# A change to a kernel

A Trainium2 kernel in Tile. Each change is traced through the code before it is run; then its result is given, and at the end why.

## The inputs

From the reference program:

~~~python
D_MODEL = 1024
BATCH = 1
SEQ = 256
DEPTH = 2
HEAD_DIM = 64
N_MIXERS = 2
DSW_GROUPS = ((128, 1), (512, 4), (2048, 16))
DSW_N_GROUPS = len(DSW_GROUPS)
DSW_HEADS_PER_GROUP = D_MODEL // (2 * HEAD_DIM)
DSW_HEADS = DSW_N_GROUPS * DSW_HEADS_PER_GROUP
DSW_OUT_WIDTH = DSW_HEADS_PER_GROUP * HEAD_DIM
MOBA_HEADS = D_MODEL // HEAD_DIM
MOBA_BLOCK = 256
MOBA_TOPK = 3
MOBA_Q_CHUNK = 32
D_FF = 4 * D_MODEL
REL_BUCKETS = 32
REL_MAX_DISTANCE = 2048
BIAS_HEADS = max(DSW_HEADS, MOBA_HEADS)
N_A_LAYERS = (DEPTH + 1) // 2
N_B_LAYERS = DEPTH // 2
EPS = 1e-6
NEG = -1e30
SCALE = HEAD_DIM ** -0.5
N_META = 16
N_Q_HEADS = 8
N_KV_HEADS = 2
GROUP = N_Q_HEADS // N_KV_HEADS
ATTN_WIDTH = N_Q_HEADS * HEAD_DIM
KV_WIDTH = N_KV_HEADS * HEAD_DIM
WINDOW = 128
BLOCK = 128
CONV_CH = D_MODEL // 2
CONV_WIDTH = 31
N_BUCKETS = 32
MAX_DISTANCE = 128
D_FF_2 = 2816
N_EXPERTS = 8
TOP_K = 2
D_EXPERT = 1408
N_DENSE = (DEPTH + 1) // 2
N_MOE = DEPTH // 2
ALPHA = (2 * DEPTH) ** 0.25
def setup_inputs(seed=0):
    out = dict(first_inputs(seed))
    for name, value in second_inputs(seed + 1).items():
        if name != "x":
            out[name + "_2"] = value
    return out
def setup_inputs(seed=0):
    import zlib
    import numpy as np
    out = dict(_drawn_inputs(seed))
    spreads = {}
    factors = {'norm_mix': 3.956,
     'a_q_gain': 8.0,
     'a_k_gain': 8.0,
     'b_q_gain': 8.0,
     'b_k_gain': 8.0,
     'conv_b_2': 4.421,
     'conv_ln_g_2': 6.049,
     'conv_ln_b_2': 8.0,
     'sinks_2': 8.0,
     'rel_bias_2': 2.677}
    for name, (base, spread) in spreads.items():
        noise = np.random.default_rng([zlib.crc32(name.encode()), seed]).standard_normal(out[name].shape)
        drawn = base * np.exp(spread * noise) if base else spread * noise
        out[name] = __import__('jax').numpy.asarray(drawn.astype(out[name].dtype))
    for name, factor in factors.items():
        out[name] = (out[name] * factor).astype(out[name].dtype)
    return out
~~~

## The kernel

This version passes the check below. Parts that the changes do not touch are left out, as marked.

~~~python
import math
from contextlib import ExitStack
import numpy as np
import concourse.bass as bass
import concourse.tile as tile
from concourse import mybir
from concourse._compat import with_exitstack
from concourse.masks import make_identity
import concourse._compat as _compat
def _warn_once_fixed(msg, *args, **kwargs):
    kwargs.pop("level", None)
    pass
_compat.warn_once_per_call_stack = _warn_once_fixed
_compat.log.warn_once_per_call_stack = _warn_once_fixed
try:
    import concourse.bass as _b
    _b.log.warn_once_per_call_stack = _warn_once_fixed
except Exception:
    pass
F = mybir.dt.float32
FR = mybir.dt.float32r
BF = mybir.dt.bfloat16
I32 = mybir.dt.int32
U32 = mybir.dt.uint32
AF = mybir.ActivationFunctionType
OP = mybir.AluOpType
AX = mybir.AxisListType
D = 1024
S = 256
M = 16
L = M + S
HD = 64
NEG = -1e30
ALPHA = 4 ** 0.25
KF = 0.703952253
KT = 4
CW = 512
PT = 2
RAWB = 5
RAWB2 = 3
HB = 5
SUMLAG = 5
RLAG = 3
SLACK = -2.0
CLAG = 4
VL = 383
RATE = 2
NLAG = 4
AHEAD = -1.0
# ... lines 50 to 55 stand in the diff
ER = (1, 1)
LS2 = 1
def _bucket(d, most):
    n = np.maximum(d, 0)
    nf = np.maximum(n, 1).astype(np.float32)
    large = 16 + (np.log(nf / np.float32(16)) / np.float32(math.log(most / 16))
                  * np.float32(16)).astype(np.int32)
    return np.where(n < 16, n, np.minimum(large, 31))
def distance_tables():
    d = 255 - np.arange(VL)
    def hot(dist, most, ok):
        t = np.zeros((33, len(dist)), np.float32)
        i = np.arange(len(dist))
        t[_bucket(dist, most)[ok], i[ok]] = 1.0
        t[32, ~ok] = 1.0
        return t
    dm = 271 - np.arange(271)
    dd = 15 - np.arange(31)
    return np.concatenate([
        hot(d, 2048, (d >= 0) & (d <= 128)),
        hot(d, 2048, (d >= 0) & (d % 4 == 0)),
        hot(d, 2048, (d >= 0) & (d % 16 == 0)),
        hot(d, 2048, d >= 0),
        hot(d, 128, (d >= 0) & (d < 128)),
        hot(dm, 128, dm >= 0),
        hot(dd, 128, dd >= 0),
    ], axis=1)
class Metered:
    def __init__(self, engine, cost):
        self.engine, self.cost, self.time = engine, cost, 0.0
    def __getattr__(self, name):
        f = getattr(self.engine, name)
        def call(*a, **k):
            self.time += self.cost(name, a, k)
            return f(*a, **k)
        return call
def _elements(t):
    return int(np.prod(t.shape[1:]))
def _product_cost(name, a, k):
    moving = k["rhs"] if "rhs" in k else a[1]
    return _elements(moving) * (4 if moving.dtype == F else 1) / 2400
def _vector_cost(name, a, k):
    ts = [t for t in list(a) + list(k.values()) if hasattr(t, "shape")]
    return max(0.2, (0.13 if name == "scalar_tensor_tensor" else 0.08) + max(map(_elements, ts)) / 960)
class Weights:
    def __init__(self, nc, vector, tensor, pool, parts):
        self.nc, self.vector, self.tensor, self.parts = nc, vector, tensor, parts
        self.dma, self.due = 0.0, {}
        self.rings = [(pool, RAWB, [])]
        self.plan, self.raw, self.hl = [], {}, {}
        self.loaded = self.split = self.piece = self.used = self.live = 0
    def add(self, w, rows, c0, cols, width=CW, whole=False):
        for c in range(c0, c0 + cols, width):
            cw = min(width, c0 + cols - c)
            kg = KT * CW // width
            for k in range(0, rows // 128, kg):
                self.plan.append((w, k, min(kg, rows // 128 - k), c, cw, whole))
    def free(self, i):
        return self.used > i if self.plan[i][5] else self.split > i
    def load(self):
        while self.loaded < len(self.plan):
            ring = [r for r in self.rings if len(r[2]) < r[1] or self.free(r[2][-r[1]])]
            if not ring:
                return
            pool, bufs, held = ring[-1]
            w, k, kt, c, cw, _ = self.plan[self.loaded]
            t = pool.tile([128, KT * CW], F, name="raw", bufs=bufs)
            t = t[:, :kt * cw].rearrange("p (k c) -> p k c", c=cw)
            v = w.rearrange("(k p) c -> p k c", p=128)[:, k:k + kt, c:c + cw]
            self.nc.sync.dma_start(t, v)
            self.dma = max(self.dma, self.tensor.time) + kt * cw / 700
            self.due[self.loaded] = self.dma + 2
            self.raw[self.loaded] = t
            held.append(self.loaded)
            self.loaded += 1
    def step(self):
        self.load()
        i = self.split
        if i >= self.loaded or (self.live >= HB and not self.plan[i][5]):
            return False
# ... lines 136 to 150 left out
        self.vector.tensor_tensor(lo, r, hi.bitcast(F), op=OP.subtract)
# ... lines 152 to 179 left out
def two_stacks_kernel(ctx: ExitStack, tc: tile.TileContext, tables,
# ... lines 181 to 192 left out
    psum = ctx.enter_context(tc.tile_pool(name="psum", bufs=1, space=bass.MemoryType.PSUM))
# ... lines 194 to 247 left out
    def since(*key, lag=1):
        return key in marks and clock[0] - marks[key] >= lag
# ... lines 250 to 287 left out
    def later(f, n=1):
        pend.append((clock[0] + n, f))
# ... lines 290 to 292 left out
    def every(g, n=1):
        later(lambda: next(g, "end") == "end" or every(g, n), n)
# ... lines 295 to 305 left out
    def wstat_rows(w, rows, X, ready, evac):
        nk = rows // 128
        acc = [psum.tile([128, 512], F, name="acc", bufs=4) for _ in range(4)]
# ... lines 309 to 323 left out
    def wstat(w, rows, c0, cols, X, n, evac, nt=1, fine=0):
        nk = rows // 128
        for c in range(c0, c0 + cols, CW):
            acc = {}
            for k in range(0, nk, KT):
                kt, cw, ws = weights[0].get(w, k, c)
                sub = 1 if (c - c0) // CW < fine else kt
                for j0 in range(0, kt, sub):
                    for m in range(cw // 128):
                        if k + j0 == 0:
                            acc[m] = psum.tile([128, 512], F, name="acc", bufs=4)
# ... lines 335 to 344 left out
    def xstat(w, rows, c, X, toks, evac, nt=1):
        acc = {}
        nk = rows // 128
        for k in range(0, nk, KT):
            kt, cw, ws = weights[0].get(w, k, c)
            for tt in range(toks):
                if k == 0:
                    acc[tt] = psum.tile([128, 512], F, name="acc", bufs=4)
                o = acc[tt][:, :cw]
                ts = slice(tt * 128, tt * 128 + 128)
                for j in range(kt):
                    xh, xl = X(k + j)
                    hi, lo = ws[j]
                    T.matmul(o, lhsT=xh[:, ts], rhs=hi, start=(k + j == 0), stop=False)
                    T.matmul(o, lhsT=xh[:, ts], rhs=lo, start=False, stop=False)
                    T.matmul(o, lhsT=xl[:, ts], rhs=hi, start=False, stop=(k + j == nk - 1))
                    if toks == 1 and j == 1 and kt > 2:
                        tick(nt)
                if k + kt == nk:
                    evac(tt, o)
                if tt == toks - 1:
                    weights[0].done()
                tick(nt)
    ident = consts.tile([128, 128], F, name="ident")
    make_identity(nc, ident)
    h = state.tile([128, 8, L], F, name="h")
    pool = ctx.enter_context(ExitStack())
    p1 = pool.enter_context(tc.tile_pool(name="p1", bufs=1))
    xin = p1.tile([128, 2, 1536], F, name="v")[:, :, :D]
    for t in range(2):
        nc.sync.dma_start(xin[:, t], x[0, t * 128:t * 128 + 128])
    pa, pg = (p1.tile([128, 512], F, name="zn", bufs=3)[:n, :128] for n in (32, 4))
    A.dma_start(pa[0:16], norm_mix.rearrange("l (k p) -> (l k) p", p=128))
    A.dma_start(pa[16:32], norm_ffn.rearrange("l (k p) -> (l k) p", p=128))
    W.load()
    for i, gn in enumerate((a_q_gain, a_k_gain, b_q_gain, b_k_gain)):
        A.dma_start(pg[i:i + 1].rearrange("o (s d) -> o s d", s=2),
                    bass.AP(tensor=gn.tensor, offset=gn.offset, ap=[[64, 1], [0, 2], [1, 64]]))
    rel1 = consts.tile([33, 24], F, name="rel1")
    G.dma_start(rel1[0:32], rel_bias)
    rel2 = consts.tile([33, 8], F, name="rel2")
    G.dma_start(rel2[0:32], rel_bias_2)
    iot = consts.tile([128, 128], F, name="iot")
    G.iota(iot, pattern=[[1, 128]], base=0, channel_multiplier=0, allow_small_or_imprecise_dtypes=True)
    before = consts.tile([128, 128], BF, name="before")
    G.memset(before, 1.0)
    G.affine_select(before, before, pattern=[[1, 128]], compare_op=OP.is_gt, fill=0.0, base=0, channel_multiplier=-1)
    ones = consts.tile([128, 128], BF, name="ones")
    G.memset(ones, 1.0)
    identr = consts.tile([128, 128], FR, name="identr")
    onesd = consts.tile([128, 128], F, name="onesd")
    onesc = consts.tile([128, 128], F, name="onesc")
    par = consts.tile([128, 36], F, name="par")
    def turn_rows(src, o, n):
        p = psum.tile([128, 512], F, name="st", bufs=3)
        T.transpose(p[:, :n], src, ident[:n, :n])
        V.tensor_copy(par[:, o:o + n], p[:, :n])
    def first_consts():
        V.memset(rel1[32:33], NEG)
        V.memset(rel2[32:33], NEG)
        V.memset(onesd, 1.0 / D)
        V.memset(onesc, 1.0 / 512)
        V.tensor_copy(identr, ident)
        turn_rows(pg, 32, 4)
    scr = {}
    Lg0 = p1.tile([128, 8, 3, 384], F, name="Lg")
    hots = [(rel1, 0, 8, 0, VL), (rel1, 8, 8, VL, VL), (rel1, 16, 8, 2 * VL, VL), (rel1, 0, 16, 3 * VL, VL),
            (rel2, 0, 8, 4 * VL, VL), (rel2, 0, 8, 5 * VL, 271), (rel2, 0, 8, 5 * VL + 271, 31)]
    nc.sync.dma_start(Lg0[:33, 0:5, 2, :VL], tables[:, :5 * VL].rearrange("p (i n) -> p i n", n=VL))
    for i in (5, 6):
        nc.sync.dma_start(Lg0[:33, i, 2, :hots[i][4]], tables[:, hots[i][3]:hots[i][3] + hots[i][4]])
    mt = p1.tile([128, 4, S], F, name="Ohi").rearrange("p k t -> p (k t)")[:M]
    scratch = p1.tile([128, 4, S], F, name="Olo").rearrange("p k t -> p (k t)")
    pb = scratch[:104, 0:128]
    dwr = scratch[:124, 128:384].rearrange("p (l c) -> p l c", l=2)
    rt = scratch[:, 384:448].rearrange("p (k e) -> p k e", k=8)
    parb = consts.tile([128, 104 + 248], F, name="parb")
    sinkb = consts.tile([128, 16], F, name="sinkb")
    rg = consts.tile([128, 8, 9], F, name="rg")
    rsum = consts.tile([128, 2, 8], F, name="rsum")
    for i, (a, n) in enumerate(((emb_ln_g, 8), (emb_ln_b, 8), (ln1_g, 16), (ln1_b, 16), (ln2_g, 16), (ln2_b, 16))):
        r0 = (0, 8, 16, 32, 48, 64)[i]
        v = a.rearrange("(k p) -> k p", p=128) if i < 2 else a.rearrange("l (k p) -> (l k) p", p=128)
        nc.sync.dma_start(pb[r0:r0 + n], v)
    for i, a in enumerate((conv_b, conv_ln_g, conv_ln_b)):
        nc.sync.dma_start(pb[80 + 8 * i:88 + 8 * i], a.rearrange("l (k p) -> (l k) p", p=128))
    for l in range(2):
        nc.sync.dma_start(dwr[:, l], conv_dw[l].rearrange("j (k p) -> (j k) p", p=128))
    nc.sync.dma_start(sinkb, bass.AP(tensor=sinks.tensor, offset=sinks.offset, ap=[[0, 128], [1, 16]]))
# ... lines 434 to 444 stand in the diff
            if i < 3:
                mark("bias", i)
                G.dma_start(Lg0[:, :, i, 0:128], skew(i, 0, 8, 128, 128))
                G.dma_start(Lg0[:, :, i, 128:384], skew(i, 0, 8, 0, 256))
            yield
    def skew(i, h0, nh, off, n, rows=128):
        a = scr[i][:]
        w = a.ap[0][0]
        return bass.AP(tensor=a.tensor, offset=a.offset + h0 * w + off, ap=[[1, rows], [w, nh], [1, n]])
    Lm = consts.tile([128, 17], F, name="Lm")
    def meta_bias():
        a = scr[6][:]
        w = a.ap[0][0]
        for g in range(2):
            for pr in range(2):
                r0, h0 = 64 * g + 32 * pr, 4 * g + pr
                G.dma_start(Lm[r0:r0 + 32, 1:17], bass.AP(
                    tensor=a.tensor, offset=a.offset + h0 * w, ap=[[2 * w, 2], [1, 16], [1, 16]]))
                G.dma_start(Lm[r0:r0 + 32, 0:1], bass.AP(
# ... lines 464 to 470 stand in the diff
        V.tensor_copy(parb, p[:, :352])
        yield
        V.memset(rg[:, :, 8:9], 1.0 / D)
        V.tensor_tensor(rg[:, :, 0:8], rt, parb[:, 24:32, None].to_broadcast([128, 8, 8]), op=OP.mult)
        V.tensor_tensor(rt, rt, parb[:, 40:48, None].to_broadcast([128, 8, 8]), op=OP.mult)
# ... lines 476 to 486 stand in the diff
        mark("setup")
        yield
    def temp(n):
        return work.tile([128, L], F, name="tmp", bufs=6)[:, :n]
    def split_into(hi, lo, src):
        A.activation(hi, src, AF.Copy)
        V.tensor_tensor(lo, src, hi.bitcast(F), op=OP.subtract)
    def rsqrt_steps(xt, y, a):
        V.tensor_scalar(y.bitcast(I32), xt.bitcast(I32), -0.5, float(0x5f1ffff9), op0=OP.mult, op1=OP.add)
        s, c = -1.0, 2.38924456
        for i in range(3):
            V.tensor_tensor(a, y, y, op=OP.mult)
            yield
            V.scalar_tensor_tensor(a, a, s, xt, op0=OP.mult, op1=OP.mult)
            yield
            V.scalar_tensor_tensor(y, a, c, y, op0=OP.add, op1=OP.mult)
            yield
            s, c = -0.5 * KF * KF, 1.5
    def rsqrt(xt, y, a):
        for _ in rsqrt_steps(xt, y, a):
            pass
    def falling(a):
        d = [list(i) for i in a.ap]
        st, n = d[-1]
        return bass.AP(tensor=a.tensor, offset=a.offset + st * (n - 1), ap=d[:-1] + [[-st, n]])
    flip = [0]
    def copy_out(o, i):
        flip[0] ^= 1
        if flip[0]:
            A.activation(o, i, AF.Copy)
        else:
            V.tensor_copy(o, i)
    def new_x():
        return (state.tile([128, 8, L + 2], FR, name="xhi"), state.tile([128, 8, L + 2], FR, name="xlo"))
    def sel_x(xt, a, b):
        return lambda k: (xt[0][:, k, a:b], xt[1][:, k, a:b])
    class Rms:
        def __init__(self, g0):
            self.g0 = g0
            self.x = new_x()
            self.sum = state.tile([128, L], F, name="sum2")[:, :S]
        def add(self, k):
            self.take(k)
            self.square(k)
        def take(self, k):
            g = par[:, self.g0 + k:self.g0 + k + 1]
            hk = h[:, k, M:]
            hi, lo = self.x[0][:, k, M:L], self.x[1][:, k, M:L]
            A.activation(hi, hk, AF.Copy, scale=g)
            V.scalar_tensor_tensor(lo, hk, g, hi.bitcast(F), op0=OP.mult, op1=OP.subtract)
        def square(self, k):
            hk = h[:, k, M:]
            if k == 0:
                A.activation(self.sum, hk, AF.Square)
            else:
                sq = temp(S)
                A.activation(sq, hk, AF.Square)
                V.tensor_tensor(self.sum, self.sum, sq, op=OP.add)
        def end(self):
            p = psum.tile([128, 512], F, name="st", bufs=3)
            T.matmul(p[:, :S], lhsT=onesd, rhs=self.sum, start=True, stop=True)
            self.ms = state.tile([128, L], F, name="sum1")[:, :S]
            V.tensor_scalar(self.ms, p[:, :S], 1e-6, None, op0=OP.add)
        def token_major(self):
            p = psum.tile([128, 512], F, name="st", bufs=3)
            for t in range(2):
                T.transpose(p[:, t * 128:t * 128 + 128], self.ms[:, t * 128:t * 128 + 128], ident)
            xt = work.tile([128, 2], F, name="msxt", bufs=1)
            V.tensor_copy(xt, p.rearrange("p (t c) -> p t c", c=128)[:, 0:2, 0])
            self.e = work.tile([128, 2], F, name="mse", bufs=1)
            V.tensor_scalar(self.e, xt, 1e-6, None, op0=OP.mult)
            y = work.tile([128, 2], F, name="msy", bufs=1)
            rsqrt(xt, y, work.tile([128, 2], F, name="msa", bufs=1))
            self.r = work.tile([128, 2], F, name="msr", bufs=1)
            V.tensor_scalar(self.r, y, KF, None, op0=OP.mult)
        def squared(self):
            y, a = (state.tile([128, L], F, name=nm)[:, :S] for nm in ("rstd", "sum2"))
            yield from rsqrt_steps(self.ms, y, a)
            self.r2 = state.tile([128, L], F, name="mean")[:, :S]
            V.scalar_tensor_tensor(self.r2, y, KF * KF, y, op0=OP.mult, op1=OP.mult)
    def centre(beta, c0):
# ... lines 568 to 575 left out
        p = psum.tile([128, 512], F, name="st", bufs=3)
# ... lines 577 to 585 left out
    class Norm:
# ... lines 587 to 595 left out
        def evac(self, m, acc):
            assert since("centred", lag=0)
# ... lines 598 to 602 left out
        def add(self, k):
# ... lines 604 to 606 left out
            A.activation(hi, hk, AF.Copy, scale=g)
            V.scalar_tensor_tensor(lo, hk, g, hi.bitcast(F), op0=OP.mult, op1=OP.subtract)
            later(lambda: self.sums(k), SUMLAG)
        def sums(self, k):
            hk = self.hk(k)
            if k == 0:
                self.s1, self.s2 = (state.tile([128, L], F, name=nm)[:, :self.n] for nm in ("sum1", "sum2"))
                A.activation(self.s2, hk, AF.Square)
            else:
                sq = temp(self.n)
                A.activation(sq, hk, AF.Square)
                V.tensor_tensor(self.s1, h[:, 0, self.c0:] if k == 1 else self.s1, hk, op=OP.add)
                V.tensor_tensor(self.s2, self.s2, sq, op=OP.add)
        def end(self):
            n = self.n
            p = psum.tile([128, 512], F, name="st", bufs=3)
            T.matmul(p[:, :n], lhsT=onesd, rhs=self.s1, start=True, stop=True)
            q = psum.tile([128, 512], F, name="st", bufs=3)
            T.matmul(q[:, :n], lhsT=onesd, rhs=self.s2, start=True, stop=True)
            self.mean = state.tile([128, L], F, name="mean")[:, :n]
            self.y = state.tile([128, L], F, name="rstd")[:, :n]
            msq = temp(n)
            A.activation(msq, p[:, :n], AF.Square)
            A.activation(self.mean, p[:, :n], AF.Copy)
            v = temp(n)
            V.scalar_tensor_tensor(v, q[:, :n], 1e-5, msq, op0=OP.add, op1=OP.subtract)
            rsqrt(v, self.y, temp(n))
            mark("norm")
        def fix(self, raw, n, o=None, p=128):
            t = temp(n)[:p]
            V.scalar_tensor_tensor(t, self.mean[:p], raw[:, n:n + 1], raw[:, :n], op0=OP.mult, op1=OP.subtract)
            o = t if o is None else o
            V.scalar_tensor_tensor(o, t, -KF, self.y[:p], op0=OP.mult, op1=OP.mult)
            return o, raw[:, n + 1:n + 2]
        def normalise(self, x2):
            g, b = [self.col(self.g0, k) for k in range(8)], [self.col(self.b0, k) for k in range(8)]
            for s in range(10):
                if s < 8:
                    hk = self.hk(s)
                    V.tensor_tensor(hk, hk, self.mean, op=OP.subtract)
                    V.scalar_tensor_tensor(hk, hk, KF, self.y, op0=OP.mult, op1=OP.mult)
                k = s - 1
                if 0 <= k < 8:
                    hk = self.hk(k)
                    if x2:
                        A.activation(x2[0][:, k, self.c0:], hk, AF.Identity, scale=g[k], bias=b[k])
                    A.activation(hk, hk, AF.Identity, scale=g[k], bias=b[k])
                k = s - 2
                if k >= 0 and x2:
                    V.tensor_tensor(x2[1][:, k, self.c0:], self.hk(k), x2[0][:, k, self.c0:].bitcast(F),
                                    op=OP.subtract)
                yield
    class LastNorm(Norm):
        def __init__(self, c0, g0, b0):
            self.c0, self.n, self.g0, self.b0 = c0, L - c0, g0, b0
            self.sums = psum.tile([128, 512], F, name="o", bufs=1)
            self.turned = {}
        def add(self, k):
            if k == 7:
                steps[0] = 0
            sq = temp(S)
            A.activation(sq, self.hk(k), AF.Square)
            later(lambda: self.turn(k, sq), 1 + k // 4)
        def turn(self, k, sq):
            j = k // 4
            halves = [slice(128 * t, 128 * t + 128) for t in range(2)]
            for t, ts in enumerate(halves):
                c = 16 * t
                T.matmul(self.sums[:, c:c + 9], lhsT=self.hk(k)[:, ts], rhs=rg[:, k], start=(k + t == 0),
                         stop=(k == 7), skip_group_check=True)
                T.matmul(self.sums[:, c + 9:c + 10], lhsT=sq[:, ts], rhs=onesd[:, 0:1], start=False, stop=(k == 7),
                         skip_group_check=True)
            for t, ts in enumerate(halves):
                if (j, t) not in self.turned:
                    nm, bufs = ("acc", 4) if j else ("st", 3)
                    self.turned[j, t] = psum.tile([128, 512], F, name=nm, bufs=bufs)
                T.transpose(self.turned[j, t][:, k % 4 * 128:k % 4 * 128 + 128], self.hk(k)[:, ts], ident)
    def first_layer(l, rms, pool):
        marks.clear()
        nG, nH = (3, 8) if l == 0 else (1, 16)
# ... lines 687 to 698 stand in the diff
            A.dma_start(Lg[:, :, 0, 0:128], skew(3, 0, 16, 128, 128))
            A.dma_start(Lg[:, :, 0, 128:384], skew(3, 0, 16, 0, 256))
        later(rms.end, RLAG + 1)
        later(rms.token_major, RLAG + 2)
        Xf = sel_x(rms.x, M, L)
        mx = pool.tile([128, nH, 2, nG], F, name="mx")
        nmx = pool.tile([128, nH, 2], F, name="nmx")
        den = pool.tile([128, nH, 2], F, name="den")
        rden = pool.tile([128, nH, 2], F, name="rden")
        gs = pool.tile([128, 2], F, name="gs")
        def gains():
            for i, sc in ((0, 0.125), (1, 1.0)):
                V.tensor_scalar(gs[:, i:i + 1], par[:, 32 + 2 * l + i:33 + 2 * l + i], sc * KF, None, op0=OP.mult)
        later(gains, 2)
        halves = ((0, slice(0, 128)), (1, slice(128, 384)))
        ob = {}
        def qk(g, i, dst):
            ss = work.tile([128, 2, 8], F, name="ss", bufs=2)
            y = work.tile([128, 2, 8], F, name="qy", bufs=2)
            accs = []
            def evac(tt, acc):
                accs.append(acc)
                sq = pool.tile([128, 512], F, name="zn", bufs=3)
                A.activation(sq, acc, AF.Square)
                later(lambda: V.tensor_reduce(ss[:, tt], sq.rearrange("p (h d) -> p h d", d=64), AX.X, OP.add))
                if tt == 1:
                    later(norm, 2)
            def norm():
                V.scalar_tensor_tensor(ss, ss, 1.0 / 64, rms.e[:, :, None].to_broadcast([128, 2, 8]),
                                       op0=OP.mult, op1=OP.add)
                rsqrt(ss, y, work.tile([128, 2, 8], F, name="qa", bufs=1))
                for t in range(2):
                    zn = pool.tile([128, 512], F, name="zn", bufs=3)
                    V.tensor_tensor(zn.rearrange("p (h d) -> p h d", d=64),
                                    accs[t].rearrange("p (h d) -> p h d", d=64),
                                    y[:, t, :, None].to_broadcast([128, 8, 64]), op=OP.mult)
                    later(lambda t=t, zn=zn: turn(t, zn), 2 + t)
            def turn(tt, zn):
                p = psum.tile([128, 512], F, name="st", bufs=3)
                for b in range(4):
                    T.transpose(p[:, b * 128:b * 128 + 128], zn[:, b * 128:b * 128 + 128], ident)
                o = dst[:, :, tt * 128:tt * 128 + 128]
                A.activation(o if i else falling(o), p.rearrange("p (i t) -> p i t", i=4), AF.Copy,
                             scale=gs[:, i:i + 1])
                mark("qk", g, i, tt)
            return evac
        def vv(c):
            def evac(tt, acc):
                A.activation(v[:, tt, c:c + 512], acc, AF.Copy, scale=rms.r[:, tt:tt + 1])
                mark("v", c, tt)
            return evac
        qks, sp, O = {}, {}, []
        def scored(u):
            return since("bias", u[0] if l == 0 else 3) and all(since("qk", u[0], i, t) for i in range(2) for t in range(2))
        def score(u):
            g, i = u
            q, k = qks[g]
            hp = slice(64 * (i % 2), 64 * (i % 2) + 64)
            j = i % 8 // 2
            sp[u] = p = psum.tile([128, 512], F, name="st", bufs=3)
            T.matmul(p[:, 0:128], lhsT=q[hp, j, 0:128], rhs=k[hp, j, 0:128], start=True, stop=True)
            T.matmul(p[:, 128:384], lhsT=q[hp, j, 128:256], rhs=k[hp, j, 0:256], start=True, stop=True)
        def biased(u):
            g, i = u
            g = g if l == 0 else 0
            p = sp.pop(u)
            for t, c in halves:
                V.tensor_tensor_reduce(Lg[:, i, g, c], p[:, c], Lg[:, i, g, c], 1.0, -3.0e38, OP.add, OP.max,
                                       mx[:, i, t, g:g + 1])
            if g == nG - 1:
                V.tensor_reduce(nmx[:, i], mx[:, i], AX.X, OP.max, negate=True)
            mark("s", i, g)
        def exps(i):
            for t, c in halves:
                A.activation(Lg[:, i, :, c], Lg[:, i, :, c], AF.Exp, bias=nmx[:, i, t:t + 1],
                             accum_out=den[:, i, t:t + 1])
        def shares(i):
            V.reciprocal(rden[:, i], den[:, i])
            for t, c in halves:
                V.tensor_scalar(Lg[:, i, :, c], Lg[:, i, :, c], rden[:, i, t:t + 1], None, op0=OP.mult)
            mark("p", i)
        def turns(u):
            i, g = u
            sp["t", u] = p = psum.tile([128, 512], F, name="st", bufs=3)
            for b in range(3):
                T.transpose(p[:, b * 128:b * 128 + 128], Lg[:, i, g, b * 128:b * 128 + 128], ident)
        def turned(u):
            i, g = u
            copy_out(Lg[:, i, g], sp.pop(("t", u))[:, :384])
            mark("t", i, g)
        def pv_ready(i):
            return (all(since("t", i, g, lag=LT[l]) for g in range(nG)) and
                    all(since("v", c, t) for c in range(0, nv, 512) for t in range(2)))
        def pv(i):
            if i % 2 == 0:
                ob[0] = psum.tile([128, 512], F, name="o", bufs=1)
            o = ob[0][64 * (i % 2):64 * (i % 2) + 64]
            for g in range(nG):
                c = g * 512 + i * 64
                T.matmul(o[:, 0:256], lhsT=v[:, 0, c:c + 64], rhs=Lg[:, i, g, 0:256], start=(g == 0), stop=False,
                         skip_group_check=True)
                T.matmul(o[:, 128:256], lhsT=v[:, 1, c:c + 64], rhs=Lg[:, i, g, 256:384], start=False,
                         stop=(g == nG - 1), skip_group_check=True)
        def pv_out(i):
            if not O:
                O.extend(pool.tile([128, o_kt, S], FR, name=nm) for nm in ("Ohi", "Olo"))
            if i % 2:
# ... lines 806 to 812 stand in the diff
                          lambda: free() - len([1 for u in sp if u[0] != "t"])))
        lanes.append(lane(range(nH), lambda i: all(since("s", i, g, lag=LS[l]) for g in range(nG)), exps, shares, lambda: ER[l]))
        lanes.append(lane(units, scored, score, biased, lambda: min(RATE, free() - len(sp))))
        cols = A_COLS if l == 0 else B_COLS
        for g in range(3 if l == 0 else 2):
            if g == 2:
                wait(lambda: since("s", 7, 0, lag=0))
# ... lines 820 to 825 stand in the diff
        def add_h(m, acc):
            V.tensor_tensor(h[:, m, M:], h[:, m, M:], acc, op=OP.add)
            if m:
                nrm.take(m - 1)
        wstat_rows(wo[l], 128 * o_kt, lambda k: (O[0][:, k], O[1][:, k]), lambda k: since("o", k, lag=0), add_h)
        nrm.take(7)
        drain()
        return nrm
    def first_ffn(l, nrm, nxt, pool):
        ahi = pool.tile([128, 32, S], FR, name="ahi")
        alo = pool.tile([128, 32, S], FR, name="alo")
        def norm():
            for k in range(8):
                nrm.square(k)
                yield
            yield
            nrm.end()
            yield
            yield from nrm.squared()
            if l:
                yield from centre(1.0, 0)
        every(norm(), 2)
        us = {}
        def relu2(m, acc):
            us[m] = u = temp(S)
            A.activation(u, acc, AF.Relu)
            V.tensor_tensor(u, u, u, op=OP.mult)
            for k in [m - 1] + [m] * (m % 4 == 3):
                if k in us:
                    split_into(ahi[:, k], alo[:, k], us.pop(k))
        wstat(w1[l], D, 0, 4096, sel_x(nrm.x, M, L), S, relu2, fine=1)
        nx = nxt()
        def add_f(m, acc):
            u = temp(S)
            V.tensor_tensor(u, acc, nrm.r2, op=OP.mult)
            nx.real(m, u)
        wstat(w2[l], 4096, 0, D, lambda k: (ahi[:, k], alo[:, k]), S, add_f)
        return nx
    def rms_real(self, m, u):
        V.tensor_tensor(h[:, m, M:], h[:, m, M:], u, op=OP.add)
        for k in [m - 1] * (m % 4 > 0) + [m] * (m % 4 == 3):
            self.take(k)
            later(lambda k=k: self.square(k), RLAG)
    Rms.real = rms_real
    class EmbNorm(Norm):
        def real(self, m, u):
            assert since("centred", lag=0)
            V.tensor_tensor(h[:, m, M:], h[:, m, M:], u, op=OP.add)
            self.made(m)
    rms = Rms(0)
    for k in range(8):
        p = psum.tile([128, 512], F, name="st", bufs=3)
        for t in range(2):
            T.transpose(p[:, t * 128:t * 128 + 128], xin[:, t, k * 128:k * 128 + 128], ident)
        V.tensor_copy(h[:, k, M:], p[:, :S])
        if k == 1:
            turn_rows(pa, 0, 32)
        if k >= 2:
            rms.take(k - 2)
        if k in (5, 7):
            W.step()
    for k in (6, 7):
        rms.take(k)
    later(first_consts)
    later(lambda: [rms.square(k) for k in range(4)])
    later(lambda: [rms.square(k) for k in range(4, 8)], 2)
    nrm = first_layer(0, rms, p1)
    pool.close()
    with ExitStack() as ph:
        pool = ph.enter_context(tc.tile_pool(name="p2", bufs=1))
        rms = first_ffn(0, nrm, lambda: Rms(8), pool)
    with ExitStack() as ph:
        pool = ph.enter_context(tc.tile_pool(name="p3", bufs=1))
        nrm = first_layer(1, rms, pool)
    with ExitStack() as ph:
        pool = ph.enter_context(tc.tile_pool(name="p4", bufs=1))
        norm = first_ffn(1, nrm, lambda: EmbNorm(0, 0, 8), pool)
    def rows_of(t, a, b):
        for i, v in enumerate((a, b)):
            A.dma_start(t[:, i * D:i * D + D], bass.AP(tensor=v.tensor, offset=v.offset + D, ap=[[0, 128], [1, D]]))
        return t[:, :D], t[:, D:2 * D]
    def second_layer(l, norm, pool):
# ... lines 908 to 929 left out
        def prepare():
            while not since("norm", lag=NLAG):
# ... lines 932 to 934 left out
            for m in range(4):
                while not since("raw", 4 + m):
# ... lines 937 to 949 left out
        later(norm.end, SUMLAG + 1)
# ... lines 951 to 954 left out
        wait(lambda: since("h"))
# ... lines 956 to 958 left out
        def conv():
            for m0 in (0, 2):
                for j in range(31):
                    for m in (m0, m0 + 1):
                        while not since("gx", m):
# ... lines 964 to 972 left out
        def conv_norm():
            yield from conv()
            while not since("s", 7):
                yield
            p = psum.tile([128, 512], F, name="st", bufs=3)
# ... lines 978 to 984 left out
            p = psum.tile([128, 512], F, name="st", bufs=3)
# ... lines 986 to 994 left out
            while not since("sig"):
# ... lines 996 to 1022 left out
        def v_turn():
            p = psum.tile([128, 512], F, name="st", bufs=3)
# ... lines 1025 to 1036 left out
        def score(i):
            hp = slice(64 * (i % 2), 64 * (i % 2) + 64)
            g, m = i // 4, i // 2
            sp[i] = p = psum.tile([128, 512], F, name="st", bufs=3)
# ... lines 1041 to 1058 left out
        def turns(i):
            P = Lg[:, i]
            sp["a", i] = pa_ = psum.tile([128, 512], F, name="st", bufs=3)
# ... lines 1062 to 1064 left out
            sp["b", i] = pb_ = psum.tile([128, 512], F, name="st", bufs=3)
# ... lines 1066 to 1072 left out
        def pv(i):
            if i % 2 == 0:
                ob[0] = psum.tile([128, 512], F, name="o", bufs=1)
# ... lines 1076 to 1080 left out
            mmv = lambda cols, a, b, st, sp: T.matmul(o[rows, cols], lhsT=a, rhs=b, start=st, stop=sp,
# ... lines 1082 to 1091 left out
        def meta():
            p = psum.tile([128, 512], F, name="st", bufs=3)
# ... lines 1094 to 1108 left out
            p = psum.tile([128, 512], F, name="st", bufs=3)
# ... lines 1110 to 1114 left out
            p = psum.tile([128, 512], F, name="st", bufs=3)
# ... lines 1116 to 1127 left out
        lanes.append(lane(range(8), lambda i: since("t", i) and not bg, pv, pv_out))
        lanes.append(lane(range(8), lambda i: since("p", i) and not bg, turns, turned))
        lanes.append(lane(range(8), lambda i: since("s", i, lag=LS2), exps, shares))
# ... lines 1131 to 1149 left out
        wait(lambda: since("gx", 3, lag=0))
# ... lines 1151 to 1154 left out
        every(centre(ALPHA, c0))
# ... lines 1156 to 1158 left out
        wait(lambda: since("cu", lag=0))
# ... lines 1160 to 1176 left out
    def second_ffn(norm, pool):
# ... lines 1178 to 1182 left out
        def prepare():
            while not since("norm", lag=NLAG):
# ... lines 1185 to 1187 left out
            for m in range(4):
                while not since("raw", 1, m):
# ... lines 1190 to 1198 left out
        later(norm.end, SUMLAG + 1)
# ... lines 1200 to 1207 left out
        wait(lambda: since("h"))
# ... lines 1209 to 1244 left out
    def experts(pool, base, oht, ya, oh0=None):
# ... lines 1246 to 1250 left out
        def gather(e):
# ... lines 1252 to 1254 left out
            for k in range(8):
                q = psum.tile([128, 512], F, name="acc", bufs=4)
# ... lines 1257 to 1264 left out
            for i in range(2):
                q = psum.tile([128, 512], F, name="acc", bufs=4)
# ... lines 1267 to 1275 left out
        def expert(e):
# ... lines 1277 to 1284 left out
            def ue(c):
                def f(_, acc):
# ... lines 1287 to 1289 left out
                    def turn():
                        q = psum.tile([128, 512], F, name="acc", bufs=4)
# ... lines 1292 to 1296 left out
                    later(turn, 3)
# ... lines 1298 to 1301 left out
            def de(c):
                def f(_, acc):
# ... lines 1304 to 1308 left out
                    def scatter():
                        for t in range(2):
                            if (t, c) not in ya:
                                nm = "o" if (t, c) == (1, 512) else "st"
                                ya[t, c] = psum.tile([128, 512], F, name=nm, bufs=1 if nm == "o" else 3)
# ... lines 1314 to 1317 left out
                        if (e, c) == (7, 0):
                            later(lambda: whole(0))
                    later(scatter, 3)
# ... lines 1321 to 1337 left out
        for e in range(8):
            if e % 2 and e < 7:
                every(gather(e + 1), 3)
            if e == 6:
# ... lines 1342 to 1344 left out
                every(whole_tokens(), 6)
# ... lines 1346 to 1367 left out
    with ExitStack() as ph:
# ... lines 1369 to 1373 left out
        st = temp(20).rearrange("p (t c) -> p t c", t=2)
        V.tensor_copy(st, sums[:, :, 0:10])
        mean = st[:, :, 8]
        tv, ty, tr, tn = (pool.tile([128, 2], F, name=f"tok{i}") for i in range(4))
        V.tensor_tensor(tv, mean, mean, op=OP.mult)
        V.scalar_tensor_tensor(tv, st[:, :, 9], 1e-5, tv, op0=OP.add, op1=OP.subtract)
# ... lines 1380 to 1400 left out
        for t in range(2):
            V.scalar_tensor_tensor(mc[:, t], rsum[:, 0], mean[:, t:t + 1], st[:, t, 0:8], op0=OP.mult, op1=OP.subtract)
# ... lines 1403 to 1422 left out
        q = psum.tile([128, 512], F, name="st", bufs=3)
# ... lines 1424 to 1479 left out
~~~

## The check

Each version is built for the chip and then run in the instruction-level simulator with its race detector on. The run must end, and the outputs must be finite and agree with the reference within bounds. A version can fail by a data race, a semaphore race, a deadlock, NaN or inf, wrong values, a read of memory that it has not written, or a refusal by the build. The simulator fills memory that was never written with NaN and refuses most reads of bytes that still belong to an earlier tile. Tile gives a tile its slot at its first write; tiles of one tag take their slots in the order in which the code first writes them, while other ready work may be reordered; a deadlock over slots is found when the kernel is built.

## Change 1, to the kernel above

~~~diff
--- before.py
+++ after.py
@@ -50,6 +50,8 @@
 MIX = (-1, 2)
 BEHIND = 2.0
 CT = 3
+SET0 = 3
+BORD = (0, 1, 3, 4, 5, 6, 2)
 LS = (0, 1)
 LP = (1, 1)
 LT = (1, 1)
@@ -434,11 +436,12 @@
     nc.sync.dma_start(rt, router[0].rearrange("(k p) e -> p k e", p=128))
     nc.sync.dma_start(mt, meta_tokens)
     def bias_tables():
-        for i in (0, 1, 3, 4, 5, 6, 2):
+        tabs = p1.tile([128, 2, 1536], F, name="v").rearrange("p a (b n) -> p (a b) n", n=384)
+        for i in BORD:
             r, h0, nh, o, n = hots[i]
-            p = psum.tile([128, 512], F, name="st", bufs=3)
+            p = psum.tile([128, 512], F, name="o", bufs=1)
             T.matmul(p[:nh, :n], lhsT=r[:, h0:h0 + nh], rhs=Lg0[:33, i, 2, :n], start=True, stop=True)
-            t = p1.tile([128, 384], F, name="pT", bufs=3)
+            t = tabs[:, i]
             A.activation(t[:nh, :n], p[:nh, :n], AF.Copy)
             scr[i] = dram.tile([nh, n], F, name=f"scr{i}")
             G.dma_start(scr[i], t[:nh, :n])
@@ -464,7 +467,7 @@
                     tensor=sinks.tensor, offset=sinks.offset + h0, ap=[[2, 2], [0, 16], [1, 1]]))
     def late_params():
         meta_bias()
-        p = psum.tile([128, 512], F, name="st", bufs=3)
+        p = psum.tile([128, 512], F, name="o", bufs=1)
         T.transpose(p[:, :104], pb, ident[:104, :104])
         for l in range(2):
             T.transpose(p[:, 104 + 124 * l:228 + 124 * l], dwr[:, l], ident[:124, :124])
@@ -476,11 +479,11 @@
         V.tensor_reduce(rsum[:, 0], rg[:, :, 0:8].rearrange("p k e -> p e k"), AX.X, OP.add)
         V.tensor_reduce(rsum[:, 1], rt.rearrange("p k e -> p e k"), AX.X, OP.add)
         yield
-        p = psum.tile([128, 512], F, name="st", bufs=3)
+        p = psum.tile([128, 512], F, name="o", bufs=1)
         T.matmul(p[:, :16], lhsT=onesd, rhs=rsum, start=True, stop=True)
         V.tensor_scalar(rsum, p[:, :16].rearrange("p (t e) -> p t e", t=2), float(D), None, op0=OP.mult)
         yield
-        p = psum.tile([128, 512], F, name="st", bufs=3)
+        p = psum.tile([128, 512], F, name="o", bufs=1)
         for k in range(8):
             T.transpose(p[:, k * M:k * M + M], mt[:, k * 128:k * 128 + 128], ident[:M, :M])
         V.tensor_copy(h[:, :, 0:M], p[:, :8 * M].rearrange("p (k t) -> p k t", k=8))
@@ -687,12 +690,11 @@
         nv = 512 * nG if l == 0 else 1024
         o_kt = 4 if l == 0 else 8
         Lg = pool.tile([128, nH, nG, 384], F, name="Lg") if l else Lg0
-        v = pool.tile([128, 2, nv], F, name="v")
         if l == 0:
             def setup():
                 yield from bias_tables()
                 yield from late_params()
-            later(lambda: every(setup()), 5)
+            later(lambda: every(setup()), SET0)
         else:
             mark("setup")
             mark("bias", 3)
@@ -806,7 +808,7 @@
                 split_into(*(falling(t[:, i // 2].rearrange("p (t c) -> p t c", c=128)) for t in O),
                            ob[0][:, :S].rearrange("p (t c) -> p t c", c=128))
                 mark("o", i // 2)
-        free = lambda: 3 if since("setup") else 2
+        free = lambda: 3
         units = [(g, i) for g in range(3) for i in range(8)] if l == 0 else [(i // 8, i) for i in range(16)]
         lanes.append(lane(range(nH), pv_ready, pv, pv_out))
         lanes.append(lane([(i, g) for i in range(nH) for g in range(nG)], lambda u: since("p", u[0], lag=LP[l]), turns, turned,
@@ -820,6 +822,7 @@
             qks[g] = [pool.tile([128, 4, S], F, name="qk", bufs=4) for _ in range(2)]
             for i in range(2):
                 xstat(a_qkv if l == 0 else b_qkv, D, cols[2 * g + i], Xf, 2, qk(g, i, qks[g][i]))
+        v = pool.tile([128, 2, nv], F, name="v")
         for c in range(0, nv, 512):
             xstat(a_qkv if l == 0 else b_qkv, D, cols[(6 if l == 0 else 4) + c // 512], Xf, 2, vv(c))
         nrm = Rms(16 + 8 * l)
~~~

### Trace

1. The diff, hunk by hunk.
- Constants: `SET0 = 3` and `BORD = (0, 1, 3, 4, 5, 6, 2)`.
- `bias_tables`: staging moves from three `pT` slots to one p1 tile of tag `v`, viewed as `tabs`. PSUM moves from `st` (3 banks) to `o` (1 bank).
- `late_params`: three PSUM tiles move from `st` to `o`.
- `first_layer`: the `v` allocation moves below the q/k loop, and the setup delay goes from 5 to `SET0`.
- `free`: always 3 instead of 2 before the mark `setup`.

2. Shape of `tabs`. `[128, 2, 1536]` under `"p a (b n) -> p (a b) n"` with n=384 gives b=4 and 2·4 = 8 rows. The stride of a is 1536 = 4·384, so a and b merge evenly. Indices run 0 to 6. The widest write is `t[:nh, :n]` with n=VL=383 ≤ 384 and nh ≤ 16. Row 3 ends at element 1535 and row 4 starts at 1536. No slice overlaps another, and nothing passes row 6 (end 2688 of 3072).

3. Who holds the tag `v` in p1? First `xin`, written by two sync DMAs and read by `T.transpose(..., xin[:, t, ...], ident)` for k=0..7. All of these are coded before `first_layer(0, rms, p1)`. Next comes `tabs`, whose first write is the Scalar copy for i=0. Last is the real `v`, shape `[128, 2, 512*3]`. All three have the same size, 12288 bytes per partition, so the slot does not grow. The three `pT` slots disappear (3·1536 bytes), so p1 shrinks.

4. Can `tabs` fail to be released before `v` is first written, making a slot cycle? The setup is queued at clock +3, and `every` makes its first step one tick later, at about 4. With seven yields, i=0 runs at 4, i=1 at 5, a middle one (i=4) at 7, and the last (i=2) at 10. `v` is first written by `A.activation(v[:, tt, c:c + 512], acc, ...)`, inside an xstat that follows six q/k xstats. Each of those gives 2 weight groups × 2 token tiles = 4 ticks, at least 24 in all. The last reader of `tabs`, `G.dma_start(scr[2], ...)`, is therefore coded about 14 ticks before. None of those DMAs needs `v`. That order leaves no cycle.

5. What would have happened had `v` kept its old place? A slot is given at first write, so the early call did not claim it. The moved line still matters for Python names: `vv` and `pv` close over `v`. `vv(c)` is built after the assignment. `pv` runs only once `pv_ready` sees `since("v", c, t)`, a mark set in that evac. `pv_ready` itself uses only `nv`. In layer 1 the line moves too; its pool p3 has a fresh `v`, with no other user printed. No unbound name arises.

6. Inputs of the bias products two ticks earlier. `rel1[32:33]` and `rel2[32:33]` are set by `first_consts`, queued at +1 before `first_layer`; the first bias matmul is at about 4. Rows 0:32 come from G DMAs coded far above. The tables in `Lg0[:33, i, 2, :]` come from sync DMAs, also coded above. All reads follow writes in code order, so Tile attaches the waits.

7. Does the order still protect the tables? `G.dma_start(Lg0[:, :, i, 0:128], ...)` with i=2 overwrites group 2, where every table lives. `BORD` keeps 2 last, so its matmul and those of 0, 1, 3, 4, 5, 6 read before the overwrite is coded. For i=0 and 1, the writes touch groups 0 and 1 only. The write-after-read on group 2 is tracked.

8. PSUM tag `o`, one bank. Banks: acc 4 + st 3 + o 1 = 8, unchanged. Bias i+1's matmul needs the bank that bias i's Scalar copy reads; that copy is coded in the same step, ahead of the next allocation. `late_params` uses at most 104 + 248 = 352 columns, within 512, and each tile is copied out before the yield. Its copies go to `parb`, `rsum` and `h[:, :, 0:M]`; none waits for a later `o` tile. Every matmul there has `start=True`, and the transposes are not accumulated. The Trainium skill (PSUM) says `first_mm` clears bits over the bank and written quadrants; one tile owns the bank at a time, so no open group is hurt.

9. Can `pv`'s `o` tile interleave with setup's? `late_params` takes steps 11 to 14; its last allocation and copy are in the step that marks `setup`. `pv` needs all `v` marks, beyond tick 24. The first `ob[0]` tile comes later in code, and its first matmul on each row half starts the group afresh. Layer order is clean.

10. `free` at 3 from the start. Two `sp` tiles may now be held in `st` before setup ends, while `turn` also wants one. Does that close a cycle? A held tile is released by `biased`, which needs the score matmul and the `Lg0` bias DMA. Those need `scr[i]`, `tabs` and an `o` bank, and no later `st` tile. Since the bias products left `st`, a full `st` cannot stop the bias they wait for. `rms.end`, at tick 4, and `token_major`, at 5, precede any score, which requires both q and k turned. The later `turn` tile only waits on the Vector reduction. The lane limit `min(RATE, free() - len(sp))` is at most 2.

11. DRAM and meta bias. `meta_bias` reads `scr[6]`, written in BORD's sixth step, before `late_params`. `skew(3, ...)` in layer 1 reads `scr[3]`, written long before. Contents of the tables are unchanged, since only the staging place differs. Operands stay legal: the Scalar engine reads PSUM and writes SBUF, while the DMA touches SBUF and DRAM only.

12. The bodies of `tick`, `lane` and `wait` are left out; the tick counts rest on their printed uses. The margin of about 14 ticks for `tabs` and 10 for `o` is wide.

13. Weighing: no fault followed from any step. The riskiest access is the reuse of slot `v` by `tabs` between `xin` and the real `v`; the allocation moved after the q/k xstats, with BORD's seven short steps well before it, closes it. Next is `st` filling under `free = 3`, closed by setup's move to `o`. The forecast is that the check should be met.

Verdict before the run: it passes the check (chance of passing: 88 in 100).

### Result

The version passed the check.

## Why change 1 passed

A near version produced NaN or inf:

~~~text
NonfiniteError: st_531 has 5808 nonfinite elements, 94.7780678851175%
~~~

From that version to this one (the hunks that bear on the fault; 6 others are left out):

~~~diff
--- before.py
+++ after.py
@@ -51,6 +51,6 @@
 BEHIND = 2.0
 CT = 3
-BORD = (0, 1, 2, 3, 4, 5, 6)
-PTB = 3
+SET0 = 3
+BORD = (0, 1, 3, 4, 5, 6, 2)
 LS = (0, 1)
 LP = (1, 1)
~~~

It could break most easily in the shared group 2 of `Lg0`. All seven distance tables sit in `Lg0[:33, i, 2, :n]`, and the step for i=2 then executes `G.dma_start(Lg0[:, :, i, 0:128], ...)` and the 128:384 copy over that same group. `BORD = (0, 1, 3, 4, 5, 6, 2)` puts that step last, so every table is read by its matmul first. The rule comes from the code: Tile orders conflicting accesses as they are coded, and it cannot restore a table whose overwrite is coded before its read.

The near version had `BORD = (0, 1, 2, 3, 4, 5, 6)`. Its third step overwrote the tables of 3 to 6. The next product, i=3, has nh=16 and n=383, so 6128 elements, and 5808/6128 is the reported 94.778%. Its PSUM tile was still named `st`, as in `st_531`. The likely arithmetic is `NEG` in `rel1[32:33]` times a masked bias near -1e30, about 1e60, beyond fp32. The message does not name the writer, but the count fits that product exactly.

The kernel before the change already had the safe order as a literal. The moves of `p` to `o` and of `t` to `tabs` are not needed to explain that failure; `st_531` in the message and `PTB = 3` in the near version suggest that it had neither.

On a chip. No chip run of this version is shown, and a pass in the simulator leaves that open.

The trace in hindsight. Step 7 decided it: index 2 last, so all reads of group 2 precede its overwrite.

Step 13 is false in "the allocation moved after the q/k xstats" as what closes slot `v`. A slot goes at first write, and `v` is first written in the evac of `vv`, coded after the six q/k xstats in either place.

Step 10 is false in "only waits on the Vector reduction". `turn` reads `zn`, written by a later `V.tensor_tensor`, and also needs a free `st` slot.

Steps 4, 9 and 12 rest on left-out `tick`, `lane` and `wait`. The pass settles, for the simulator, the doubts on slots of `v`, `o` and `st`.

To carry over. When a loop order becomes a constant and the loop reads tables from a buffer that one of its own steps overwrites, list the tables still unread at that step. Reordering is safe only if none remain.
